# A change to a kernel

A Trainium2 kernel in raw Bass. Each change is traced through the code before it is run; then its result is given, and at the end why.

## The inputs

From the reference program:

~~~python
D_MODEL = 1024
BATCH = 1
SEQ = 2048
DEPTH = 1
DEC_BATCH = 8
DEC_SEQ = 1
PAST_LEN = 4096
PAGE_SIZE = 128
GLA_HEADS = 4
GLA_DV = D_MODEL // 2 // GLA_HEADS
GLA_DK = GLA_DV // 2
GLA_WIDTH = GLA_HEADS * GLA_DV
GLA_KWIDTH = GLA_HEADS * GLA_DK
GLA_RANK = 16
GLA_TAU = 16.0
GLA_CHUNK = 64
SWA_HEADS = 8
SWA_HD = 64
SWA_KV_HEADS = 2
SWA_GROUP = SWA_HEADS // SWA_KV_HEADS
SWA_WIDTH = SWA_HEADS * SWA_HD
SWA_KVWIDTH = SWA_KV_HEADS * SWA_HD
WINDOW = 128
MIX_WIDTH = GLA_WIDTH + SWA_WIDTH
EPS = 1e-6
NEG_INF = -1e30
SPLITS = (GLA_KWIDTH, GLA_KWIDTH, GLA_WIDTH, GLA_WIDTH, GLA_RANK,
          SWA_WIDTH, SWA_KVWIDTH, SWA_KVWIDTH, SWA_WIDTH)
IN_WIDTH = sum(SPLITS)
SPLIT_POINTS = [int(o) for o in np.cumsum(SPLITS)[:-1]]
kernel_name = "hymba_gla_swa_sink_step"
_drawn_inputs = setup_inputs
def setup_inputs(seed: int = 0) -> dict:
    key = jax.random.key(seed)
    ks = jax.random.split(key, 16)
    w_buf = min(WINDOW, PAST_LEN)
    f32 = jnp.float32
    return {
        "x_prompt": jax.random.normal(ks[0], (BATCH, SEQ, D_MODEL), f32),
        "x_sample": jax.random.normal(ks[1], (DEC_BATCH, DEC_SEQ, D_MODEL), f32),
        "state_gla": 0.5 * jax.random.normal(ks[2], (DEPTH, DEC_BATCH, GLA_HEADS, GLA_DK, GLA_DV), f32),
        "cache_win_k": jax.random.normal(ks[3], (DEPTH, DEC_BATCH, w_buf, SWA_KV_HEADS, SWA_HD), f32),
        "cache_win_v": jax.random.normal(ks[4], (DEPTH, DEC_BATCH, w_buf, SWA_KV_HEADS, SWA_HD), f32),
        "norm_in": 1.0 + 0.01 * jax.random.normal(ks[5], (DEPTH, D_MODEL), f32),
        "w_in": jax.random.normal(ks[6], (DEPTH, D_MODEL, IN_WIDTH), f32) * D_MODEL ** -0.5,
        "w_gate_up": jax.random.normal(ks[7], (DEPTH, GLA_RANK, GLA_KWIDTH), f32) * GLA_RANK ** -0.5,
        "b_gate": 0.1 * jax.random.normal(ks[8], (DEPTH, GLA_KWIDTH), f32),
        "gla_norm": 1.0 + 0.01 * jax.random.normal(ks[9], (DEPTH, GLA_DV), f32),
        "attn_sinks": 0.5 * jax.random.normal(ks[10], (DEPTH, SWA_HEADS), f32),
        "w_out": jax.random.normal(ks[11], (DEPTH, MIX_WIDTH, D_MODEL), f32) * MIX_WIDTH ** -0.5,
        "norm_f": 1.0 + 0.01 * jax.random.normal(ks[12], (D_MODEL,), f32),
    }
def setup_inputs(seed=0):
    import zlib
    import numpy as np
    out = dict(_drawn_inputs(seed))
    spreads = {}
    factors = {'norm_in': 3.645, 'gla_norm': 40.334, 'attn_sinks': 64.0, 'norm_f': 33.31}
    for name, (base, spread) in spreads.items():
        noise = np.random.default_rng([zlib.crc32(name.encode()), seed]).standard_normal(out[name].shape)
        drawn = base * np.exp(spread * noise) if base else spread * noise
        out[name] = __import__('jax').numpy.asarray(drawn.astype(out[name].dtype))
    for name, factor in factors.items():
        out[name] = (out[name] * factor).astype(out[name].dtype)
    return out
~~~

## The kernel

This version passes the check below. Parts that the changes do not touch are left out, as marked.

~~~python
from contextlib import ExitStack
import concourse.bass as bass
from concourse import mybir
F32 = mybir.dt.float32
F16 = mybir.dt.float16
BF16 = mybir.dt.bfloat16
I32 = mybir.dt.int32
ALU = mybir.AluOpType
ACT = mybir.ActivationFunctionType
AX = mybir.AxisListType
P = 128
D = 1024
DT = D // P
# ... lines 14 to 18 left out
HG, DK, DV = 4, 64, 128
FT = HG * DK // P
KVH, GRP, HD = 2, 4, 64
RANK = 16
GROUPS = [("gqk", 512), ("sq", 512), ("sklow", 272), ("gv", 512), ("gg", 512), ("sg", 512)]
COL = {}
_c = 0
for _name, _n in GROUPS:
    COL[_name] = _c
    _c += _n
IN_W = _c
OUT_GROUPS = 2
NG = len(GROUPS) + OUT_GROUPS
# ... lines 32 to 38 stand in the diff
P_TOP = float(2 ** 14)
V_UNIT = float(2.0 ** -15)
SCORE_FLOOR = float(2.0 ** -60)
# ... lines 42 to 48 stand in the diff
    def __init__(self, off, j=None):
        self.off, self.j = off, j
        self.p = off % 2
    @property
    def n(self):
        return self.off if self.j is None else self.j * 2 + self.off
    def __add__(self, d):
        return Tile(self.off + d, self.j)
    @property
    def static(self):
        return self.j is None
    @property
    def tokens(self):
        return NS if self.static and self.off == NT else P
    @property
    def sample(self):
        return self.static and self.off == NT
class Events:
    def __init__(self, sem, names):
        self.sem, self.names = sem, names
# ... lines 69 to 73 left out
class Ring:
    def __init__(self, banks, full, freed, order, tail=None, head=None, last=None):
        self.banks, self.full, self.freed, self.order = banks, full, freed, order
# ... lines 77 to 87 left out
    def bank(self, name, t):
        if self._in_head(t):
            return self.banks[self.head.index((name, t.off)) % 2]
        return self.banks[(len(self.order) * t.p + self._index(name, t)) % 2]
# ... lines 92 to 96 left out
    def wait_freed(self, eng, name, t):
# ... lines 98 to 102 left out
        total = sum(1 for _, w in self.order if w == who)
# ... lines 104 to 117 left out
def bcast(ap, axis, n):
    ap = ap.unsqueeze(axis)
    shape = list(ap.shape)
    shape[axis] = n
    return ap.broadcast_to(shape)
def hymba_step_kernel(nc, xT_d, xq_d, xsT_d, xs_d, w_d, gin_d, gout_d, wgu_d, bg_d, sink_d, normf_d, normfT_d,
                      state_d, kcT_d, vc_d, sinks_s_d, ident_d, tri_d, lvl_d, leafscan_d, band_d, older_d, window_d,
                      y_d, ys_d, Sp_d, kp_d, vp_d, Ss_d, ksT_d, vs_d):
    with ExitStack() as ctx:
        def sb(name, shape, dt=F32):
            return ctx.enter_context(nc.sbuf_tensor(name, shape, dt))
        def sem(name):
            return ctx.enter_context(nc.semaphore(name))
# ... lines 131 to 135 left out
        xT = sb("xT", [P, DT, P])
# ... lines 137 to 141 left out
        gv = sb("gla_v", [P, 2, HG * DV])
# ... lines 143 to 149 left out
        vsc = sb("win_v_unscale", [P, 1])
# ... lines 151 to 174 left out
        lsum = sb("decay_sum_leaf", [P, FT, P])
        ogT_hi = sb("ogT_hi", [P, DT, P], F16)
        ogT_lo = sb("ogT_lo", [P, DT, P], F16)
        junk = sb("junk", [P, D], BF16)
        glT = sb("g_lowT", [RANK, P])
        ident = sb("ident", [P, P])
# ... lines 181 to 185 left out
        lvlmask = sb("level_mask", [P, 4, DK])
        leafscan = sb("leaf_scan", [P, 2, P])
        diag = sb("rstd_diag", [P, P])
        gin = sb("norm_in", [P, DT])
        gout = sb("gla_norm", [P, DT])
        wgu = sb("w_gate_up", [RANK, HG * DK])
# ... lines 192 to 200 stand in the diff
        ones = sb("ones", [P, 1])
        xst = sb("x_stat", [P, 2, 8])
        ost = sb("o_stat", [P, 8, HG])
# ... lines 204 to 208 left out
        banks = [ctx.enter_context(nc.psum_tensor(f"bank{i}", [P, 512], F32)) for i in range(8)]
        accS, accG = banks[6], banks[7]
        const_in = sem("const_in")
        w_in_sem = [sem(f"w_staged_{i}") for i in range(4)]
        xT_in = sem("xT_in")
        xq_in = sem("xq_in")
# ... lines 215 to 222 stand in the diff
        w_hi_done = sem("w_hi_done")
        w_lo_done = sem("w_lo_done")
        first_in = sem("first_in")
# ... lines 226 to 228 left out
        pj = Ring(banks[0:2], sem("proj_full"), {"act": sem("proj_freed_act"), "dve": sem("proj_freed_dve")},
                  [("bc", "dve"), ("gqk", "act"), ("sq", "dve"), ("sklow", "dve"), ("gv", "dve"),
                   ("gg", "act"), ("sg", "act")],
                  [("bc", "dve"), ("gqk", "act"), ("sq", "act"), ("sklow", "dve"), ("gv", "dve"), ("low", "act"),
# ... lines 233 to 240 stand in the diff
                        ("y0", "dve"), ("y1", "dve")])
        tr = Ring(banks[4:6], sem("turn_full"), {"act": sem("turn_freed_act"), "dve": sem("turn_freed_dve")},
# ... lines 243 to 250 left out
        act_u = Events(sem("act_norm"), ["ssq", "ln", "exp", "hi"])
        dve_u = Events(sem("dve_norm"), ["ms", "n0", "n1", "rstd", "diag", "lo"])
# ... lines 253 to 255 left out
        pool_w = Events(sem("pool_win"), ["gs"])
# ... lines 257 to 267 left out
        dve_o = Events(sem("dve_out"), ["sg", "amw", "oms", "on0", "on1", "orstd", "gg", "am", "amc", "rsc", "gsc0",
# ... lines 269 to 314 left out
        def w_slice(g, w_in, w_out):
            if g < len(GROUPS):
                return w_in[:, :, COL[GROUPS[g][0]]:COL[GROUPS[g][0]] + GROUPS[g][1]]
            c = (g - len(GROUPS)) * D // OUT_GROUPS
            return w_out[:, :, c:c + D // OUT_GROUPS]
        def group_width(g):
# ... lines 321 to 326 stand in the diff
            s = LEVELS[l]
            b = bsum[:, :, :].rearrange("p f (b c) -> p (f b) c", c=2 * s)
            o = EX[:, l].rearrange("p f (b c) -> p (f b) c", c=2 * s)
            mid = b[:, :, s - 1:s].broadcast_to([P, FT * P // (2 * s), s])
# ... lines 331 to 337 left out
        def _(sp):
            def load_x(t):
                n = t.tokens
                if not (t.static and t.off < 1):
                    dve_u.wait(sp, "lo", t + -1)
                if t.sample:
                    sp.dma_start(xT[:, :, 0:n], xsT_d).then_inc(xT_in, 16)
# ... lines 345 to 349 left out
                src = xs_d if t.sample else xq_d[bass.ds(t.n, 1)].rearrange("a p c -> (a p) c")
                sp.dma_start(xq[0:n, :], src).then_inc(xq_in, 16)
            def load_w(i):
# ... lines 353 to 356 left out
                if before:
                    sp.wait_ge(w_hi_done, 2 * (before[-1] + 1))
# ... lines 359 to 367 left out
            for dst, src in ((gout[:, :], gout_d), (wgu[:, :], wgu_d), (bg[:, :], bg_d), (sink[:, :], sink_d), (normf[:, :], normf_d),
# ... lines 369 to 372 left out
                sp.dma_start(dst, src).then_inc(const_in, 16)
            for i in range(4, NG):
                load_w(i)
            sp.wait_ge(w_lo_done, NG)
# ... lines 377 to 404 left out
            for h in range(HG):
                r, f = DK * (h % 2), h // 2
                sp.dma_start(Sp_d[h], S_bd[r:r + DK, f, h % 2, :]).then_inc(tail_out, 16)
# ... lines 408 to 419 left out
        def _(pe):
# ... lines 421 to 427 left out
            def bc(t):
                n = t.tokens
                pj.wait_free(pe, "bc", t)
                dve_u.wait(pe, "diag", t)
                nc.tensor.matmul(pj.bank("bc", t)[:, 0:n], ones[0:n, :].broadcast_to([n, P]), diag[0:n, 0:n],
                                 start=True, stop=True).then_inc(pj.full, 1)
            def features(t, bank, at_, c0, ntile, step=P):
                n = t.tokens
                for f in range(ntile):
                    c = c0 + f * P
                    mm = split_product(bank[:, at_ + f * step:at_ + f * step + n],
                                       [(w_hi[:, d, c:c + P], w_lo[:, d, c:c + P],
                                         u_hi[:, t.p, d, 0:n], u_lo[:, t.p, d, 0:n]) for d in range(DT)])
                return mm
            def rows(t, bank, at_, c0, width, d0=0, d1=DT):
                n = t.tokens
                return split_product(bank[0:n, at_:at_ + width],
                                     [(u_hi[:, t.p, d, 0:n], u_lo[:, t.p, d, 0:n],
                                       w_hi[:, d, c0:c0 + width], w_lo[:, d, c0:c0 + width]) for d in range(d0, d1)],
                                     start=d0 == 0, stop=d1 == DT)
            def proj_rest(t, name, d0, d1=DT):
# ... lines 449 to 459 stand in the diff
                pj.wait_free(pe, name, t)
# ... lines 461 to 479 stand in the diff
                    mm.then_inc(pj.full, 1)
            def scores(t, pair):
# ... lines 482 to 484 left out
                if pair == 0:
                    pj.wait_freed(pe, "sq", t)
                    pj.wait_freed(pe, "sklow", t)
# ... lines 488 to 506 left out
            def values(t, u):
                if u == 0:
                    if t.static and t.off == 0:
                        pe.wait_ge(z_taken, 1)
                    else:
                        dve_o.wait(pe, "sg", t + -1)
# ... lines 513 to 523 left out
            def turn_low(t):
                tr.wait_free(pe, "glT", t)
                pj.wait_freed(pe, "sklow", t + 1)
# ... lines 527 to 682 left out
            def s_out_proj():
                bank = s_begin("y")
                after(pe, "dve_lo")
                for k in range(DT):
                    c = k * P
                    mm = split_product(bank[:, k * NS:k * NS + NS],
                                       [(wo_hi[:, f, c:c + P], wo_lo[:, f, c:c + P], s_ogh[:, f, :], s_ogl[:, f, :])
# ... lines 690 to 716 stand in the diff
                if not early:
                    proj(nxt, "gqk")
                    scores(t, 0)
                    proj(nxt, "sq")
# ... lines 721 to 727 stand in the diff
                values(t, 1)
# ... lines 729 to 738 stand in the diff
                level_scores(t, "L1", 0)
                values(t, 3)
# ... lines 741 to 755 stand in the diff
                proj_rest(nxt, "sg", 5)
                out_proj(t, 0)
                if not (t.static and t.off + 2 > NT):
                    bc(t + 2)
# ... lines 760 to 762 left out
            proj(S, "gqk")
# ... lines 764 to 803 left out
        def _(act):
# ... lines 805 to 814 left out
            def split_u(t):
                n = t.tokens
                pj.wait_freed(act, "bc", t)
                if not (t.static and t.off < 2):
                    pj.wait_full(act, "sg", t + -2)
                nc.scalar.copy(u_hi[:, t.p, :, 0:n], xT[:, :, 0:n]).then_inc(act_u.sem, 1)
            def take_qk(t):
# ... lines 822 to 825 left out
                nc.scalar.activation(gk[:, t.p, :, 0:n], bank[:, 2:4, 0:n], ACT.Identity,
                                     scale=inv[:, 0:1]).then_inc(pj.freed["act"], 1)
            def take_sq(t):
                n = t.tokens
                pj.wait_full(act, "sq", t)
                bank = pj.bank("sq", t)[:, :].rearrange("p (f c) -> p f c", f=4)
                if t.sample:
                    nc.scalar.activation(s_q[:, :, 0:n], bank[:, :, 0:n], ACT.Identity,
                                         scale=invq[:, 1:2]).then_inc(pj.freed["act"], 1)
                else:
                    nc.scalar.activation(q16[:, t.p, 0], bank, ACT.Identity, scale=V_UNIT).then_inc(act_q.sem, 1)
            def take_gate(t, g):
                n, name = t.tokens, ("gg", "sg")[g]
                pj.wait_full(act, name, t)
                if g == 0 and not (t.static and t.off == 0):
                    tr.wait_full(act, "og1", t + -1)
                nc.scalar.activation(gates[0:n, g * 512:g * 512 + 512], pj.bank(name, t)[0:n, :], ACT.Silu,
                                     scale=inv[0:n, 4 + g:5 + g]).then_inc(pj.freed["act"], 1)
# ... lines 844 to 846 left out
            def first_take_low():
                act.wait_ge(low_turned, 1)
                nc.scalar.copy(glT[:, :], accS[0:RANK, 0:P]).then_inc(low_taken, 1)
# ... lines 850 to 859 left out
            def decays(t):
# ... lines 861 to 865 left out
                nc.scalar.activation(EX[:, S_LEAFQ], EX[:, S_LEAFQ], ACT.Exp, scale=1 / TAU).then_inc(act_g.sem, 1)
                pool_g.wait(act, "D", t)
                dve_g.wait(act, "D", t)
                nc.scalar.activation(EX[:, 0:5], EX[:, 0:5], ACT.Exp, scale=1 / TAU).then_inc(act_g.sem, 1)
# ... lines 870 to 876 left out
            def probs_hi(t, u):
                tr.wait_full(act, f"pt{u}", t)
                if u >= 2:
                    pe_pv.wait(act, f"pv{u - 2}", t)
                elif not (t.static and t.off == 0):
                    pe_pv.wait(act, f"pv{u + 2}", t + -1)
                nc.scalar.activation(PT[:, u % 2, 0, 0], tr.bank(f"pt{u}", t)[:, 0:2 * P].rearrange(
                    "p (h c) -> p h c", h=2), ACT.Identity, scale=P_TOP).then_inc(act_p.sem, 1)
# ... lines 885 to 887 left out
            def take_kst(t):
                tr.wait_full(act, "KST", t)
                nc.scalar.copy(KST[:, :], tr.bank("KST", t)[:, 0:2 * P]).then_inc(tr.freed["act"], 1)
            def head_norm(t):
                n = t.tokens
                pe_o.wait(act, "o", t)
                for h in range(HG):
                    sq_ = nc.scalar.activation(junk[0:n, h * DV:h * DV + DV], accG[0:n, h * DV:h * DV + DV], ACT.Square,
                                               accum_out=ost[0:n, 0, h:h + 1])
# ... lines 897 to 900 left out
                nc.scalar.activation(ost[0:n, 3, :], ost[0:n, 2, :], ACT.Exp, scale=-0.5).then_inc(act_o.sem, 1)
            def take_out(t, g):
# ... lines 903 to 905 left out
                nc.scalar.copy(ogT_hi[:, 4 * g:4 * g + 4, 0:n], bank[:, :, 0:n]).then_inc(act_o.sem, 1)
            def final_norm(t):
                n = t.tokens
                at_ring.wait_freed(act, "y1", t)
                nc.scalar.activation(junk[0:n, :], xres[0:n, :], ACT.Square, accum_out=hst[0:n, 0:1]
                                     ).then_inc(act_o.sem, 1)
                dve_o.wait(act, "hms", t)
# ... lines 913 to 938 stand in the diff
            def s_low():
                pj.wait_full(act, "low", S)
                nc.scalar.copy(glT[:, 0:NS], pj.bank("low", S)[0:RANK, 0:NS]).then_inc(pj.freed["act"], 1)
            def s_take_gates():
                pj.wait_full(act, "gates", S)
                bank = pj.bank("gates", S)[:, 0:DT * NS].rearrange("p (d b) -> p d b", d=DT)
                nc.scalar.activation(s_gates[:, 0:4], bank[:, 0:4], ACT.Silu, scale=inv[:, 4:5])
                nc.scalar.activation(s_gates[:, 4:8], bank[:, 4:8], ACT.Silu, scale=inv[:, 5:6]
                                     ).then_inc(pj.freed["act"], 1)
# ... lines 948 to 963 left out
            def s_rsqrt(x, ln, out, ready, names):
# ... lines 965 to 967 left out
                s_step(out, ln, ACT.Exp, scale=-0.5)
            for dst, src in ((ident[:, :], ident_d), (gin[:, :], gin_d)):
                act.dma_start(dst, src).then_inc(first_in, 16)
# ... lines 971 to 997 stand in the diff
                if early:
                    log_gate(t)
                else:
                    take_qk(nxt)
                probs(t, 0)
# ... lines 1003 to 1017 stand in the diff
                probs(t, 3)
# ... lines 1019 to 1024 stand in the diff
                    square_rows(t + 2)
                head_norm(t)
                log_gate(nxt)
# ... lines 1028 to 1031 left out
                take_gate(nxt, 0)
# ... lines 1033 to 1064 left out
        def _(dve):
            V = nc.vector
            def rsqrt_step(ev, names, a, y0, tmp, y, t, gain=1.0):
                V.tensor_tensor(tmp, y0, y0, ALU.mult).then_inc(ev.sem, 1)
                ev.wait(dve, names[0], t)
                V.scalar_tensor_tensor(out=tmp, in0=tmp, scalar=-0.5 * gain, in1=a, op0=ALU.mult,
                                       op1=ALU.mult).then_inc(ev.sem, 1)
                ev.wait(dve, names[1], t)
                V.scalar_tensor_tensor(out=y, in0=tmp, scalar=1.5 * gain, in1=y0, op0=ALU.add,
                                       op1=ALU.mult).then_inc(ev.sem, 1)
                ev.wait(dve, names[2], t)
            def mean_square(t):
                s = xst[0:t.tokens, t.p]
                act_u.wait(dve, "ssq", t)
                V.tensor_scalar(s[:, 1:2], s[:, 0:1], 1.0 / D, EPS, ALU.mult, ALU.add).then_inc(dve_u.sem, 1)
# ... lines 1080 to 1086 stand in the diff
            def scale_u(t):
# ... lines 1088 to 1095 stand in the diff
                V.tensor_tensor(u_lo[:, t.p, :, 0:n], xT[:, :, 0:n], u_hi[:, t.p, :, 0:n],
                                ALU.subtract).then_inc(dve_u.sem, 1)
            def take_kv(t):
                n = t.tokens
                pj.wait_full(dve, "sklow", t)
                bank = pj.bank("sklow", t)
                if t.sample:
                    V.tensor_scalar(s_knew[:, :], bank[:, 0:n], inv[:, 2:3], None, ALU.mult)
                    V.tensor_scalar(s_vnew, bank[0:n, P:2 * P], inv[0:n, 2:3], None, ALU.mult)
                else:
                    k = k16[:, t.p]
                    V.tensor_scalar(k[:, 0, P:2 * P], bank[:, 0:P], V_UNIT, None, ALU.mult).then_inc(dve_k.sem, 1)
                    V.tensor_scalar(vf[:, t.p, :], bank[:, P:2 * P], V_UNIT, None, ALU.mult)
                    if t.static and t.off == NT - 1:
                        V.tensor_scalar(k_last, bank[:, 0:P], inv[:, 2:3], None, ALU.mult)
                    dve_k.wait(dve, "kh", t)
                    V.scalar_tensor_tensor(out=k[:, 1, P:2 * P], in0=bank[:, 0:P], scalar=V_UNIT,
                                           in1=k[:, 0, P:2 * P], op0=ALU.mult, op1=ALU.subtract)
                V.tensor_scalar(glow[0:n, t.p, :], bank[0:n, 2 * P:2 * P + RANK], inv[0:n, 2:3], None,
                                ALU.mult).then_inc(pj.freed["dve"], 1)
            def split_v(t):
                v = v16[:, t.p]
                pj.wait_freed(dve, "sklow", t)
                V.tensor_copy(v[:, 0], vf[:, t.p])
                V.tensor_tensor(vdiff[:, :], vf[:, 1 - t.p], vf[:, t.p], ALU.subtract).then_inc(dve_v.sem, 1)
                dve_v.wait(dve, "vd", t)
                V.tensor_tensor(v[:, 1], vf[:, t.p], v[:, 0], ALU.subtract)
                V.tensor_copy(v[:, 2], vdiff[:, :]).then_inc(dve_v.sem, 1)
                dve_v.wait(dve, "vh", t)
                V.tensor_tensor(v[:, 3], vdiff[:, :], v[:, 2], ALU.subtract).then_inc(dve_v.sem, 1)
            def take_sq(t):
                act_q.wait(dve, "qh", t)
                V.scalar_tensor_tensor(out=q16[:, t.p, 1], in0=pj.bank("sq", t)[:, :].rearrange(
                    "p (f c) -> p f c", f=GRP), scalar=V_UNIT, in1=q16[:, t.p, 0], op0=ALU.mult, op1=ALU.subtract
                                       ).then_inc(pj.freed["dve"], 1)
            def take_gv(t):
                n = t.tokens
                pj.wait_full(dve, "gv", t)
                V.tensor_scalar(gv[0:n, t.p, :], pj.bank("gv", t)[0:n, :], inv[0:n, 3:4], None,
                                ALU.mult).then_inc(pj.freed["dve"], 1)
            def take_z(t):
# ... lines 1137 to 1140 left out
                z.then_inc(tr.freed["dve"], 1)
# ... lines 1142 to 1264 left out
            def mean_heads(t):
                o = ost[0:t.tokens]
                act_o.wait(dve, "oss", t)
                V.tensor_scalar(o[:, 1, :], o[:, 0, :], 1.0 / DV, EPS, ALU.mult, ALU.add).then_inc(dve_o.sem, 1)
            def gate_gla(t):
# ... lines 1270 to 1273 left out
                pj.wait_freed(dve, "gg", t)
                for h in range(HG):
                    g = gates[0:n, h * DV:h * DV + DV]
                    gg = V.scalar_tensor_tensor(out=g, in0=accG[0:n, h * DV:h * DV + DV], scalar=o[:, 5, h:h + 1],
                                                in1=g, op0=ALU.mult, op1=ALU.mult)
                gg.then_inc(dve_o.sem, 1)
            def scale_rows(t):
                n = t.tokens
                a = amax[0:n]
                dve_o.wait(dve, "gg", t)
# ... lines 1284 to 1296 left out
            def take_out(t, g):
                n = t.tokens
                act_o.wait(dve, f"hi{g}", t)
                bank = tr.bank(f"og{g}", t)[:, :].rearrange("p (f c) -> p f c", f=4)
                V.tensor_tensor(ogT_lo[:, 4 * g:4 * g + 4, 0:n], bank[:, :, 0:n], ogT_hi[:, 4 * g:4 * g + 4, 0:n],
                                ALU.subtract).then_inc(tr.freed["dve"], 1)
            def residual(t, groups=range(OUT_GROUPS)):
# ... lines 1304 to 1306 left out
                for g in groups:
                    at_ring.wait_full(dve, f"y{g}", t)
                    x = xres[0:n, g * 512:g * 512 + 512]
                    V.scalar_tensor_tensor(out=x, in0=at_ring.bank(f"y{g}", t)[0:n, :], scalar=isc[0:n, g:g + 1],
                                           in1=x, op0=ALU.mult, op1=ALU.add).then_inc(at_ring.freed["dve"], 1)
            def final_norm(t):
# ... lines 1313 to 1315 left out
                V.tensor_scalar(h[:, 1:2], h[:, 0:1], 1.0 / D, EPS, ALU.mult, ALU.add).then_inc(dve_o.sem, 1)
                act_o.wait(dve, "hexp", t)
# ... lines 1318 to 1365 stand in the diff
                    lo.then_inc(w_lo_done, 1)
            S = Tile(NT)
            def s_done(ins):
                ins.then_inc(smp["dve"].sem, 1)
            def s_freed(ins):
                ins.then_inc(pj.freed["dve"], 1)
# ... lines 1372 to 1465 left out
            def s_split_out():
                after(dve, "dve_gg")
                pj.wait_freed(dve, "pv", S)
                s_done(V.tensor_reduce(s_am[:, 0, :], s_og.rearrange("p d b -> p b d"), AX.X, ALU.max,
                                       apply_absolute_value=True))
# ... lines 1471 to 1483 left out
            def s_residual():
# ... lines 1485 to 1490 left out
                half = DT // OUT_GROUPS
# ... lines 1492 to 1502 left out
            def s_final_norm():
                after(dve, "act_hexp")
                rsqrt_step(smp["dve"], ["hn0", "hn1", "hr"], s_hn[:, 1, :], s_hn[:, 3, :], s_hn[:, 4, :],
                           s_hn[:, 5, :], Tile(0))
                s_done(V.tensor_tensor(s_y, s_y, bcast(s_hn[:, 5, :], 1, DT), ALU.mult))
                after(dve, "dve_hn")
                s_done(V.tensor_tensor(s_y, s_y, bcast(normfT[:, :], 2, NS), ALU.mult))
            V.memset(ones[:, :], 1.0).then_inc(ones_set, 1)
            V.memset(k16[:, 0, :, 0:P], 0.0)
# ... lines 1512 to 1524 stand in the diff
                    first_take_z()
# ... lines 1526 to 1548 stand in the diff
                    V.tensor_scalar(nsig[:, :], invq[:, 1:2], inv[:, 2:3], -1.0 / (V_UNIT * V_UNIT), ALU.mult, ALU.mult
                                    ).then_inc(scored, 1)
                    dve.wait_ge(scored, 1)
# ... lines 1552 to 1570 stand in the diff
                    row_max(t, 1)
                if not early:
                    take_sq(nxt)
                take_pt(t, 0)
                take_pt(t, 1)
# ... lines 1576 to 1581 stand in the diff
                if not early:
                    take_kv(nxt)
# ... lines 1584 to 1587 left out
                if not early:
# ... lines 1589 to 1681 left out
def _columns():
    import numpy as np
    heads = np.concatenate([np.arange(HD) + HD * (GRP * kv + f) for f in range(GRP) for kv in range(KVH)])
    gq, gk, gv, gg, low, sq, sk, sv, sg = np.split(
        np.arange(IN_W), np.cumsum([256, 256, 512, 512, 16, 512, 128, 128]))
    return [np.concatenate([gq, gk]), sq[heads], np.concatenate([sk, sv, low]), gv, gg, sg[heads]], heads
def kernel(**inputs):
# ... lines 1689 to 1697 left out
    rows = lambda w: w.reshape(DT, P, -1).transpose(1, 0, 2).reshape(P, -1)
    half = D // OUT_GROUPS
# ... lines 1700 to 1760 left out
~~~

## The check

Each version is built for the chip and then run in the instruction-level simulator with its race detector on. The run must end, and the outputs must be finite and agree with the reference within bounds. A version can fail by a data race, a semaphore race, a deadlock, NaN or inf, wrong values, a read of memory that it has not written, or a refusal by the build. The simulator fills memory that was never written with NaN and refuses most reads of bytes that still belong to an earlier tile. The race detector takes semaphore waits and drains, with what follows from them, as order. Queue order serves between TensorE's matmuls and transposes, except in the row-tile case below; on another engine it does not order a compute instruction's write after an earlier compute instruction's read, whatever the distance. It also counts as data races, when nothing orders them, two engines on one PSUM bank and 32-partition quadrant, reads included; two matmuls from different row tiles of one tiling mode into one bank and quadrant; and two Pool instructions in which different Q7 cores both read or both write the same 16 partitions, the cores being counted from each operand's start partition. A wait on an engine's compute instruction covers its earlier compute instructions. Most reads of SBUF or PSUM bytes last written under another tensor's name are refused, padding included.

## Change 1, to the kernel above

~~~diff
--- before.py
+++ after.py
@@ -32,7 +32,7 @@
 LEVELS = (64, 32, 16, 8)
 LEAF = 8
 LEAF_FLOOR = -20.0
-U_SCALE = float(2 ** 10)
+U_TOP = float(2 ** 10)
 W_TOP = float(2 ** 15)
 EXP_ONE = float(2 ** 23)
 O_TOP = float(2 ** 14)
@@ -42,7 +42,6 @@
 LOG_EXP_SET = "natural_log_exp_and_others"
 PREP = [2, 0, 1, 3, 4, 5, 6, 7]
 STAGE_OF = [2, 3, 1, 0, 2, 3, 1, 0]
-SUM_ROWS = 4
 DVE_LEVELS = 2
 S_LEVEL, S_STATE, S_LEAFK, S_INTER, S_LEAFQ = 0, 4, 5, 6, 7
 class Tile:
@@ -192,9 +191,10 @@
         bg = sb("b_gate", [P, FT])
         sink = sb("sinks", [P, 8])
         nsink = sb("neg_sinks", [P, 8])
-        wabs = sb("w_abs", [P, 2, DT])
-        wsq = sb("w_squares", [P, 2, DT])
         wcol = sb("w_col", [P, 4])
+        gcol = sb("gain_col", [P, 4])
+        gsq = sb("gain_squares", [P, DT])
+        ugain = sb("u_gain", [P, DT])
         gs = sb("w_scale", [P, 2, DT])
         inv = sb("inv_scale", [P, NG])
         invq = sb("inv_scale_q", [P, 2])
@@ -215,8 +215,11 @@
         xres_in = sem("xres_in")
         y_out = sem("y_out")
         tail_out = sem("tail_out")
-        w_square_sum = sem("w_square_sum_done")
-        w_row = sem("w_row_bound_done")
+        gain = sem("gain_squares_summed")
+        gain_dve = sem("gain_dve_steps")
+        gain_bound = sem("gain_bound_done")
+        w_gram = sem("w_gram_done")
+        w_row = sem("w_squares_summed")
         w_bound = sem("w_bound_done")
         w_scaled = sem("w_scale_done")
         w_dve = sem("w_dve_steps")
@@ -233,8 +236,8 @@
                    ("gates", "act"), ("z", "dve"), ("kt", "dve"), ("kv0", "dve"), ("kv1", "dve"), ("sc0", "dve"),
                    ("sc1", "dve"), ("kv2", "dve"), ("kv3", "dve"), ("pT", "dve"), ("pv", "dve"), ("o", "dve"),
                    ("ss", "dve"), ("y", "dve"), ("hs", "dve")],
-                  [("bc", 0), ("sklow", 0), ("bc", 1), ("gqk", 0), ("sklow", 1), ("gqk", 1), ("sq", 0), ("sq", 1),
-                   ("gv", 0), ("gv", 1), ("gg", 0), ("sg", 0), ("gg", 1), ("sg", 1)])
+                  [("bc", 0), ("sklow", 0), ("gqk", 0), ("bc", 1), ("sq", 0), ("sklow", 1), ("gv", 0), ("gqk", 1),
+                   ("sq", 1), ("gv", 1), ("gg", 0), ("sg", 0), ("gg", 1), ("sg", 1)])
         at_ring = Ring(banks[2:4], sem("attn_full"), {"act": sem("attn_freed_act"), "dve": sem("attn_freed_dve")},
                        [("s0", "dve"), ("s1", "dve"), ("s2", "dve"), ("s3", "dve"),
                         ("leaf0", "dve"), ("leaf1", "dve"), ("L1", "dve"), ("L2", "dve"),
@@ -321,6 +324,8 @@
             return GROUPS[g][1] if g < len(GROUPS) else D // OUT_GROUPS
         def staged(i):
             return stage[STAGE_OF[i]][:, 0:DT * group_width(PREP[i])].rearrange("p (d c) -> p d c", d=DT)
+        def gram_at(i):
+            return accG[:, P * (1 + i % 3):P * (2 + i % 3)]
         def wait_staged(eng, i):
             eng.wait_ge(w_in_sem[STAGE_OF[i]], 16 * (STAGE_OF[:i].count(STAGE_OF[i]) + 1))
         def level_differences(E, l):
@@ -449,11 +454,29 @@
                 mm = rows(t, pj.bank(name, t), 0, COL[name], 512, d0, d1)
                 if d1 == DT:
                     mm.then_inc(pj.full, 1)
+            def gain_sum():
+                pe.wait_ge(gain, 1)
+                nc.tensor.matmul(accG[:, NG:NG + 1], ones[:, :].broadcast_to([P, P]), gcol[:, 0:1],
+                                 start=True, stop=True).then_inc(gain_bound, 1)
+            def gram(i):
+                wait_staged(pe, i)
+                if i >= 3:
+                    pe.wait_ge(w_row, i - 2)
+                n = group_width(PREP[i])
+                top = staged(i).bitcast(BF16).rearrange("p d (c two) -> p d c two", two=2)[:, :, :, 1]
+                out = gram_at(i)
+                blocks = [(c, min(P, n - c)) for c in range(0, n, P)]
+                blocks = blocks[:1] + blocks[:1:-1] + blocks[1:2]
+                for d in range(DT):
+                    for c, w in blocks:
+                        mm = nc.tensor.matmul(out[0:w, 0:w], top[:, d, c:c + w], top[:, d, c:c + w],
+                                              start=d == 0 and c == 0, stop=d == DT - 1 and (c, w) == blocks[-1])
+                mm.then_inc(w_gram, 1)
             def bound(i):
                 pe.wait_ge(w_row, i + 1)
                 nc.tensor.matmul(accG[:, i:i + 1], ones[:, :].broadcast_to([P, P]), wcol[:, 0:1],
                                  start=True, stop=True).then_inc(w_bound, 1)
-            def proj(t, name, d1=DT, halfway=None):
+            def proj(t, name, d1=DT, between={}):
                 if t.static and t.off <= 1:
                     i = PREP.index([g for g, _ in GROUPS].index(name))
                     pe.wait_ge(w_lo_done, i + 1)
@@ -461,19 +484,15 @@
                 dve_u.wait(pe, "lo", t)
                 bank = pj.bank(name, t)
                 if name in ("gqk", "sq"):
-                    mm = features(t, bank, 0, COL[name], 2)
-                    if halfway is not None:
-                        bound(halfway)
-                    mm = features(t, bank, 2 * P, COL[name] + 2 * P, 2)
+                    for f in range(4):
+                        mm = features(t, bank, f * P, COL[name] + f * P, 1)
+                        for step, i in between.get(f, ()):
+                            step(i)
                 elif name == "gates":
                     mm = features(t, bank, 0, COL["gg"], DT, step=NS)
                 elif name == "sklow":
                     features(t, bank, 0, COL[name], 1)
                     mm = rows(t, bank, P, COL[name] + P, P + RANK)
-                elif halfway is not None:
-                    rows(t, bank, 0, COL[name], 512, 0, DT // 2)
-                    bound(halfway)
-                    mm = rows(t, bank, 0, COL[name], 512, DT // 2, DT)
                 else:
                     mm = rows(t, bank, 0, COL[name], 512, 0, d1)
                 if d1 == DT:
@@ -690,27 +709,31 @@
                                         for f in range(DT)])
                 mm.then_inc(pj.full, 1)
             pe.wait_ge(ones_set, 1)
+            gain_sum()
             bc(Tile(0))
+            gram(0)
             bound(0)
+            gram(1)
             bound(1)
             proj(Tile(0), "sklow")
+            gram(2)
+            bound(2)
+            proj(Tile(0), "gqk")
             bc(Tile(1))
-            bound(2)
-            proj(Tile(0), "gqk", halfway=3)
+            gram(3)
+            proj(Tile(0), "sq", between={0: [(bound, 3)], 1: [(gram, 4)], 2: [(bound, 4)]})
             proj(Tile(1), "sklow")
-            proj(Tile(1), "gqk")
-            proj(Tile(0), "sq", halfway=4)
-            proj(Tile(1), "sq")
+            gram(5)
+            proj(Tile(0), "gv", 2)
             bound(5)
-            proj(Tile(0), "gv")
+            proj_rest(Tile(0), "gv", 2)
             first_turn_low()
-            proj(Tile(1), "gv")
-            bound(6)
-            proj(Tile(0), "gg")
+            gram(6)
+            proj(Tile(1), "gqk", between={0: [(bound, 6)], 1: [(gram, 7)], 2: [(bound, 7)]})
             pe.wait_ge(init, 1)
             first_gate_up()
             scores(Tile(0), 0)
-            proj(Tile(0), "sg", halfway=7)
+            proj(Tile(1), "sq")
             def body(t):
                 nxt = t + 1
                 early = t.static and t.off == 0
@@ -721,7 +744,9 @@
                 turn_probs(t, 0)
                 turn_probs(t, 1)
                 scores(t, 1)
-                if not early:
+                if early:
+                    proj(nxt, "gv")
+                else:
                     proj(nxt, "sklow")
                     proj(nxt, "gv", 4)
                 values(t, 0)
@@ -729,10 +754,10 @@
                 turn_probs(t, 2)
                 turn_probs(t, 3)
                 if early:
-                    proj(nxt, "gg", 3)
+                    proj(t, "gg")
                 leaf_scores(t)
                 if early:
-                    proj_rest(nxt, "gg", 3, 6)
+                    proj(t, "sg")
                 else:
                     proj_rest(nxt, "gv", 4)
                 values(t, 2)
@@ -741,15 +766,11 @@
                 level_scores(t, "L2", 2)
                 turn_keys(t)
                 turn_low(t)
-                if early:
-                    proj_rest(nxt, "gg", 6)
-                else:
-                    proj(nxt, "gg", 3)
+                proj(nxt, "gg", 3)
                 gate_up(t)
                 gla_out(t)
                 state_update(t)
-                if not early:
-                    proj_rest(nxt, "gg", 3)
+                proj_rest(nxt, "gg", 3)
                 proj(nxt, "sg", 5)
                 turn_out(t, 0)
                 turn_out(t, 1)
@@ -913,26 +934,18 @@
                 nc.scalar.activation(hst[0:n, 2:3], hst[0:n, 1:2], ACT.Ln).then_inc(act_o.sem, 1)
                 act_o.wait(act, "hln", t)
                 nc.scalar.activation(hst[0:n, 3:4], hst[0:n, 2:3], ACT.Exp, scale=-0.5).then_inc(act_o.sem, 1)
-            def sum_w(i):
-                wait_staged(act, i)
-                if i >= 1:
-                    act.wait_ge(w_square_sum, i)
-                src, n = staged(i), group_width(PREP[i])
-                unread = [w.rearrange("p d c -> p (d c)").bitcast(BF16)[:, 0:n]
-                          for w in (ogT_hi[:, 0:4], ogT_hi[:, 4:8], ogT_lo[:, 0:4], ogT_lo[:, 4:8])]
-                for d in range(SUM_ROWS, DT):
-                    a = nc.scalar.activation(unread[d - SUM_ROWS], src[:, d], ACT.Square,
-                                             accum_out=wabs[:, i % 2, d:d + 1])
-                a.then_inc(w_square_sum, 1)
             def hi_w(i):
                 act.wait_ge(w_scaled, i + 1)
                 if i == len(GROUPS):
                     act.wait_ge(w_lo_done, i - 1)
                 src, hi = staged(i), w_slice(PREP[i], w_hi, wo_hi)
-                for d in range(DT):
-                    h = nc.scalar.activation(hi[:, d], src[:, d], ACT.Identity, scale=gs[:, i % 2, d:d + 1])
-                    if d % 4 == 3:
-                        h.then_inc(w_hi_done, 1)
+                for half in (slice(0, 4), slice(4, DT)):
+                    if PREP[i] < len(GROUPS):
+                        h = nc.scalar.activation(hi[:, half], src[:, half], ACT.Identity, scale=gs[:, i % 2, 0:1])
+                    else:
+                        for d in range(DT)[half]:
+                            h = nc.scalar.activation(hi[:, d], src[:, d], ACT.Identity, scale=gs[:, i % 2, d:d + 1])
+                    h.then_inc(w_hi_done, 1)
             S = Tile(NT)
             def s_step(out, x, fn, **kw):
                 nc.scalar.activation(out, x, fn, **kw).then_inc(smp["act"].sem, 1)
@@ -971,27 +984,21 @@
             nc.scalar.preload_act_table_set(LOG_EXP_SET)
             square_rows(Tile(0))
             norm_rows(Tile(0))
-            sum_w(0)
             split_u(Tile(0))
-            sum_w(1)
             for i in range(NG):
-                if i == 6:
-                    first_take_low()
                 hi_w(i)
-                if i == 1:
-                    split_u(Tile(1))
-                if i + 2 < NG:
-                    sum_w(i + 2)
-                if i == 0:
+                if i == 2:
                     square_rows(Tile(1))
                     norm_rows(Tile(1))
-                if i == 2:
+                    split_u(Tile(1))
                     take_qk(Tile(0))
-                if i == 3:
+                if i == 4:
+                    take_sq(Tile(0))
+                if i == 5:
+                    first_take_low()
+                if i == 6:
                     take_qk(Tile(1))
-                    take_sq(Tile(0))
-                if i == 4:
-                    take_sq(Tile(1))
+            take_sq(Tile(1))
             def body(t):
                 nxt = t + 1
                 early = t.static and t.off == 0
@@ -1003,15 +1010,10 @@
                 probs(t, 1)
                 if early:
                     act.wait_ge(w_lo_done, NG)
-                    probs_hi(t, 0)
-                    probs_hi(t, 1)
-                    take_gate(t, 0)
-                    take_gate(t, 1)
-                    nc.scalar.preload_act_table_set(LOG_EXP_SET)
                 else:
                     take_sq(nxt)
-                    probs_hi(t, 0)
-                    probs_hi(t, 1)
+                probs_hi(t, 0)
+                probs_hi(t, 1)
                 if early:
                     decays(t)
                 probs(t, 2)
@@ -1019,6 +1021,10 @@
                 probs_hi(t, 2)
                 probs_hi(t, 3)
                 sink_term(t)
+                if early:
+                    take_gate(t, 0)
+                    take_gate(t, 1)
+                    nc.scalar.preload_act_table_set(LOG_EXP_SET)
                 take_kst(t)
                 take_low(t)
                 if not (t.static and t.off + 2 > NT):
@@ -1080,7 +1086,7 @@
             def norm_x(t):
                 n, s = t.tokens, xst[0:t.tokens, t.p]
                 act_u.wait(dve, "exp", t)
-                rsqrt_step(dve_u, ["n0", "n1", "rstd"], s[:, 1:2], s[:, 3:4], s[:, 4:5], s[:, 5:6], t, U_SCALE)
+                rsqrt_step(dve_u, ["n0", "n1", "rstd"], s[:, 1:2], s[:, 3:4], s[:, 4:5], s[:, 5:6], t)
                 if not (t.static and t.off == 0):
                     pj.wait_full(dve, "bc", t + -1)
                 V.tensor_scalar(diag[0:n, 0:n], ident[0:n, 0:n], s[:, 5:6], None, ALU.mult).then_inc(dve_u.sem, 1)
@@ -1088,8 +1094,10 @@
                 n = t.tokens
                 dve.wait_ge(xT_in, (t.n + 1) * 16)
                 pj.wait_full(dve, "bc", t)
-                V.tensor_tensor(xT[:, :, 0:n], xT[:, :, 0:n], bcast(pj.bank("bc", t)[:, 0:n], 1, DT),
-                                ALU.mult).then_inc(pj.freed["dve"], 1)
+                for d in range(DT):
+                    u = V.scalar_tensor_tensor(out=xT[:, d, 0:n], in0=xT[:, d, 0:n], scalar=ugain[:, d:d + 1],
+                                               in1=pj.bank("bc", t)[:, 0:n], op0=ALU.mult, op1=ALU.mult)
+                u.then_inc(pj.freed["dve"], 1)
             def split_u(t):
                 n = t.tokens
                 act_u.wait(dve, "hi", t)
@@ -1318,48 +1326,54 @@
                 rsqrt_step(dve_o, ["hn0", "hn1", "hr"], h[:, 1:2], h[:, 3:4], h[:, 4:5], h[:, 5:6], t)
                 V.scalar_tensor_tensor(out=xres[0:n, :], in0=xres[0:n, :], scalar=h[:, 5:6], in1=normf[0:n, :],
                                        op0=ALU.mult, op1=ALU.mult).then_inc(dve_o.sem, 1)
-            def w_gain(g):
-                return (gin if g < len(GROUPS) else gout)[:, :]
-            def row_bound(i):
-                s, m, n = i % 2, SUM_ROWS, group_width(PREP[i])
+            def gain_squares():
+                V.tensor_tensor(gsq[:, :], gin[:, :], gin[:, :], ALU.mult).then_inc(gain_dve, 1)
+                dve.wait_ge(gain_dve, 1)
+                V.tensor_reduce(gcol[:, 0:1], gsq[:, :], AX.X, ALU.add).then_inc(gain, 1)
+            def power_steps(total, col, done, n0):
+                half_exp, unscale, scale = (col[:, k:k + 1].bitcast(I32) for k in (1, 2, 3))
+                V.tensor_scalar(half_exp, total.bitcast(I32), 24, None, ALU.logical_shift_right).then_inc(done, 1)
+                dve.wait_ge(done, n0 + 1)
+                V.tensor_scalar(scale, half_exp, -EXP_ONE, 189 * EXP_ONE, ALU.mult, ALU.add)
+                V.tensor_scalar(unscale, half_exp, EXP_ONE, 65 * EXP_ONE, ALU.mult, ALU.add).then_inc(done, 1)
+                dve.wait_ge(done, n0 + 2)
+            def gain_scale():
+                dve.wait_ge(gain_bound, 1)
+                power_steps(accG[:, NG:NG + 1], gcol, gain_dve, 1)
+                V.tensor_scalar(ugain[:, :], gin[:, :], gcol[:, 3:4], U_TOP, ALU.mult, ALU.mult).then_inc(gain_dve, 1)
+                dve.wait_ge(gain_dve, 4)
+            def square_sum(i):
                 if i >= 1:
-                    dve.wait_ge(w_scaled, i)
-                wait_staged(dve, i)
-                V.tensor_reduce(wabs[:, s, 0:SUM_ROWS], staged(i)[:, 0:SUM_ROWS], AX.X, ALU.max,
-                                apply_absolute_value=True).then_inc(w_dve, 1)
-                dve.wait_ge(w_dve, 5 * i + 1)
-                dve.wait_ge(w_square_sum, i + 1)
-                V.tensor_tensor(wabs[:, s, :], wabs[:, s, :], w_gain(PREP[i]), ALU.mult).then_inc(w_dve, 1)
-                dve.wait_ge(w_dve, 5 * i + 2)
-                V.scalar_tensor_tensor(out=wsq[:, s, 0:m], in0=wabs[:, s, 0:m], scalar=float(n), in1=wabs[:, s, 0:m],
-                                       op0=ALU.mult, op1=ALU.mult)
-                V.tensor_tensor(wsq[:, s, m:DT], wabs[:, s, m:DT], w_gain(PREP[i])[:, m:DT], ALU.mult
-                                ).then_inc(w_dve, 1)
-                dve.wait_ge(w_dve, 5 * i + 3)
-                V.tensor_reduce(wcol[:, 0:1], wsq[:, s, :], AX.X, ALU.add).then_inc(w_row, 1)
+                    dve.wait_ge(w_row, i)
+                    dve.wait_ge(w_bound, i)
+                dve.wait_ge(w_gram, i + 1)
+                V.tensor_tensor_reduce(lsum[:, 0, :], gram_at(i), ident[:, :], 1.0, 0.0, ALU.mult, ALU.add,
+                                       wcol[:, 0:1]).then_inc(w_row, 1)
             def scale_w(i):
                 g = PREP[i]
                 dve.wait_ge(w_bound, i + 1)
-                half_exp, unscale, scale = (wcol[:, k:k + 1].bitcast(I32) for k in (1, 2, 3))
-                V.tensor_scalar(half_exp, accG[:, i:i + 1].bitcast(I32), 24, None, ALU.logical_shift_right
-                                ).then_inc(w_dve, 1)
-                dve.wait_ge(w_dve, 5 * i + 4)
-                V.tensor_scalar(scale, half_exp, -EXP_ONE, 189 * EXP_ONE, ALU.mult, ALU.add)
-                V.tensor_scalar(unscale, half_exp, EXP_ONE, 65 * EXP_ONE, ALU.mult, ALU.add).then_inc(w_dve, 1)
-                dve.wait_ge(w_dve, 5 * i + 5)
-                V.tensor_scalar(gs[:, i % 2, :], w_gain(g), wcol[:, 3:4], W_TOP, ALU.mult, ALU.mult
-                                ).then_inc(w_scaled, 1)
-                c = 1.0 / W_TOP / (U_SCALE if g < len(GROUPS) else 1.0)
-                V.tensor_scalar(inv[:, g:g + 1], wcol[:, 2:3], c, None, ALU.mult)
-                if g == 2:
-                    V.tensor_scalar(vsc[:, :], wcol[:, 2:3], c / (V_UNIT * P_TOP), None, ALU.mult)
-                if g < 2:
-                    V.tensor_scalar(invq[:, g:g + 1], wcol[:, 2:3], c * DK ** -0.5, None, ALU.mult)
+                power_steps(accG[:, i:i + 1], wcol, w_dve, 2 * i)
+                if g < len(GROUPS):
+                    V.tensor_scalar(gs[:, i % 2, 0:1], wcol[:, 3:4], W_TOP, None, ALU.mult).then_inc(w_scaled, 1)
+                    c, unit = 1.0 / W_TOP / U_TOP, gcol[:, 2:3]
+                    V.tensor_scalar(inv[:, g:g + 1], wcol[:, 2:3], c, unit, ALU.mult, ALU.mult)
+                    if g == 2:
+                        V.tensor_scalar(vsc[:, :], wcol[:, 2:3], c / (V_UNIT * P_TOP), unit, ALU.mult, ALU.mult)
+                    if g < 2:
+                        V.tensor_scalar(invq[:, g:g + 1], wcol[:, 2:3], c * DK ** -0.5, unit, ALU.mult, ALU.mult)
+                else:
+                    V.tensor_scalar(gs[:, i % 2, :], gout[:, :], wcol[:, 3:4], W_TOP, ALU.mult, ALU.mult
+                                    ).then_inc(w_scaled, 1)
+                    V.tensor_scalar(inv[:, g:g + 1], wcol[:, 2:3], 1.0 / W_TOP, None, ALU.mult)
             def lo_w(i, half):
                 dve.wait_ge(w_hi_done, 2 * i + half + 1)
-                for d in (range(4), range(4, DT))[half]:
+                rows = [slice(d, d + 1) for d in range(4 * half, 4 * half + 4)]
+                if PREP[i] < len(GROUPS):
+                    rows = [slice(4 * half, 4 * half + 4)]
+                for d in rows:
+                    k = d.start if len(rows) > 1 else 0
                     lo = V.scalar_tensor_tensor(out=w_slice(PREP[i], w_lo, wo_lo)[:, d], in0=staged(i)[:, d],
-                                                scalar=gs[:, i % 2, d:d + 1],
+                                                scalar=gs[:, i % 2, k:k + 1],
                                                 in1=w_slice(PREP[i], w_hi, wo_hi)[:, d],
                                                 op0=ALU.mult, op1=ALU.subtract)
                 if half:
@@ -1512,13 +1526,15 @@
             V.memset(vf[:, 1, :], 0.0)
             V.memset(S_bd[:, :, :, :], 0.0)
             dve.wait_ge(first_in, 16 * 2)
+            gain_squares()
+            gain_scale()
             mean_square(Tile(0))
             norm_x(Tile(0))
             scale_u(Tile(0))
-            row_bound(0)
+            square_sum(0)
+            scale_w(0)
             split_u(Tile(0))
-            scale_w(0)
-            row_bound(1)
+            square_sum(1)
             for i in range(NG):
                 if i == NG - 1:
                     dve.wait_ge(w_lo_done, i)
@@ -1526,23 +1542,29 @@
                     row_max(Tile(0), 0)
                     row_max(Tile(0), 1)
                 lo_w(i, 0)
-                if i + 1 < NG:
-                    scale_w(i + 1)
-                lo_w(i, 1)
                 if i == 0:
+                    scale_w(1)
+                if i == 2:
+                    lo_w(2, 1)
                     mean_square(Tile(1))
                     norm_x(Tile(1))
+                    scale_u(Tile(1))
+                if 1 <= i < NG - 1:
+                    square_sum(i + 1)
+                    scale_w(i + 1)
+                if i == 2:
+                    split_u(Tile(1))
+                else:
+                    lo_w(i, 1)
                 if i == 1:
-                    split_u(Tile(1))
-                if i == 2:
+                    take_kv(Tile(0))
+                    split_v(Tile(0))
+                if i == 4:
+                    take_sq(Tile(0))
                     take_kv(Tile(1))
                     split_v(Tile(1))
-                if i + 2 < NG:
-                    row_bound(i + 2)
-                if i == 0:
-                    take_kv(Tile(0))
-                    split_v(Tile(0))
-                    scale_u(Tile(1))
+                if i == 5:
+                    take_gv(Tile(0))
                 if i == 3:
                     dve.wait_ge(const_in, 16 * 13)
                     V.tensor_copy(older16[:, :], window[:, :])
@@ -1552,19 +1574,13 @@
                     V.tensor_scalar(nsig[:, :], nsig[:, :], -SCORE_FLOOR, None, ALU.min)
                     V.tensor_scalar(s_sink[:, 1:2], s_sink[:, 0:1], -1.0, None, ALU.mult)
                     V.tensor_scalar(nsink[:, :], sink[:, :], -1.0, None, ALU.mult).then_inc(init, 1)
-                if i == 3:
-                    take_sq(Tile(0))
-                if i == 4:
-                    take_sq(Tile(1))
-                    take_gv(Tile(0))
-                if i == 5:
-                    take_gv(Tile(1))
             dve.wait_ge(w_lo_done, NG)
             V.memset(QE, 0.0).then_inc(init, 1)
             def body(t):
                 nxt = t + 1
                 early = t.static and t.off == 0
                 if early:
+                    take_sq(nxt)
                     sums(t)
                 else:
                     row_max(t, 0)
@@ -1576,6 +1592,7 @@
                 row_max(t, 2)
                 row_max(t, 3)
                 if early:
+                    take_gv(nxt)
                     dve.wait_ge(init, 2)
                     factors(t)
                 take_pt(t, 2)
~~~

### Trace

**Step 1: the diff in order.**
- Constants: `U_SCALE` becomes `U_TOP`; `SUM_ROWS` goes.
- Buffers: `wabs`, `wsq` go; `gcol` [P,4], `gsq` [P,8], `ugain` [P,8] come, so growth is small.
- Semaphores: `w_square_sum` goes; `gain`, `gain_dve`, `gain_bound`, `w_gram` come; `w_row` changes meaning.
- The `pj` head order is permuted.
- `gram_at(i)` is columns 128(1+i%3) to 128(2+i%3) of `accG`, which is `banks[7]`.
- PE: `gain_sum` (`accG` column 8), `gram(i)`, `proj(..., between)`, and a new prologue and first `body`.
- ACT: `sum_w` goes; `hi_w` works by halves; the prologue and gates move.
- DVE: `scale_u` per row with `ugain`; `row_bound` becomes `square_sum`; `power_steps` is shared; `scale_w`, `lo_w` and the loop are reordered.

**Step 2: the gain path.** `gain_squares()` follows `dve.wait_ge(first_in, 16 * 2)`, so `gin` and `ident` are in. It writes `gsq`, waits `gain_dve` 1, reduces into `gcol[:, 0:1]` and increments `gain`. PE waits `gain` 1, writes `accG[:, 8:9]` and increments `gain_bound`. `gain_scale` waits for it. `power_steps(..., gain_dve, 1)` waits 2 and 3, then `ugain` makes 4, which is waited for. Every byte of `gcol` columns 1 to 3 is written before it is read.

PE's next matmul into bank 7 is in `gram(0)`, after `bc(Tile(0))`. That `bc` waits "diag", which DVE increments after `gain_scale`. The read of column 8 is therefore finished before `gram(0)` writes the bank.

**Step 3: accumulation inside `gram`.** For n=512, `blocks[:1] + blocks[:1:-1] + blocks[1:2]` gives c = 0, 384, 256, 128. For n=272 it gives (0,128), (256,16), (128,128). `start` is set only at d=0, c=0, which covers 128 by 128. The 16-wide block then adds into bits already set, and the full-size last block carries `stop`. The whole group is issued with no `bound` inside it, so no other `start=True` clears its bits (the Trainium skill's PSUM page says such a clear covers the whole bank). The 1.0-weighted sum against `ident` takes the diagonal. Both matmul operands are the same bf16 view of the staged f32, the high halves, so dtypes agree and the approximation only sets a power-of-two scale.

**Step 4: `gram(i)` against the DVE reads of `accG`.** Does anything order PE's next `gram` after the DVE read of the previous `bound`? First trip:
- PE: `gram(0)` → `w_gram` 1.
- DVE `square_sum(0)`: `dve.wait_ge(w_gram, 1)`, reads `gram_at(0)`, increments `w_row` to 1.
- PE `bound(0)`: `pe.wait_ge(w_row, 1)`, writes `accG[:, 0:1]`, increments `w_bound` to 1.
- DVE `scale_w(0)`: `dve.wait_ge(w_bound, 1)`, then `power_steps(accG[:, 0:1], wcol, w_dve, 0)`, whose first instruction reads PSUM bank 7, all 128 partitions.
- PE, directly after `bound(0)`: `gram(1)`. Its waits are `wait_staged(pe, 1)`, which is `w_in_sem[3]` at 16, a DMA semaphore, and `if i >= 3`, which is not taken.

So `gram(1)` writes `accG[:, 256:384]`, all four quadrants of bank 7, with no wait on `w_dve` or `w_scaled`. The DVE read starts only after `bound(0)` has completed, and PE's next instruction is that write. The columns are disjoint (0 against 256 to 383), but the bank and quadrants are the same. The Trainium skill's PSUM page says a TensorE write and a VectorE read of one bank and quadrant collide even at disjoint columns, and that guarding must go by bank and quadrant.

Could the staging DMA supply the order? `STAGE_OF[1]` is 3, a first load, and only its arrival is waited for; it says nothing of DVE. Could `w_row` 1 cover it? That increment is on `square_sum(0)`, which comes before `scale_w(0)` in DVE order, and a wait covers earlier instructions only. The pair stays unordered on every schedule.

**Step 5: how the old form avoided it.** Previously PE touched this bank in the prologue only through `bound(i)`, which waits `w_row` i+1; the matching `row_bound(i)` follows `scale_w(i-1)` on DVE and began with `dve.wait_ge(w_scaled, i)`. The new `gram` is a bank-7 writer without such a wait; its `w_row, i - 2` protects only the reused column slot.

**Step 6: later trips.** Here the gap is not universal.
- `gram(2)`: preceded by `proj(Tile(0), "sklow")`, waiting `w_lo_done` 1. That increment is on `lo_w(0, 1)`, after `scale_w(1)` in the DVE loop. Ordered.
- `gram(3)`: preceded by `bc(Tile(1))`, waiting "diag" of tile 1, made at i=2 after `scale_w(2)` at i=1. Ordered.
- `gram(4)`: follows `bound(3)` with one feature block between and no wait on DVE after it; `pe.wait_ge(w_row, 2)` is old. It is unordered with `scale_w(3)`'s read, the same fault again.
- `gram(7)` has the same shape after `bound(6)`.

**Step 7: deadlock check on the prologue.** PE's order bc0, sklow0, gqk0, bc1, sq0, sklow1, gv0, gqk1, sq1, then gv1, gg0, sg0, gg1, sg1 in `body`, equals the new `pj` head. sklow0 needs `w_lo_done` 1, met by `lo_w(0, 1)` after `scale_w(1)`, which needs `bound(1)`, already earlier on PE. bc1 needs sklow0 freed (`take_kv` at i=1) and the tile-1 diag, fed by ACT's `norm_rows(Tile(1))` after `hi_w(2)`, which needs `scale_w(2)` at i=1. `scale_w(3)` at i=2 needs `bound(3)` inside sq0, which needs `w_lo_done` 3; `lo_w(2, 1)` is placed before it. No cycle shows in the printed lines.

**Step 8: operand legality.** `tensor_tensor_reduce` has one PSUM and one SBUF tensor input, which the vector rules allow; `scale_u` also has a single PSUM input and an SBUF pointer scalar. `lsum[:, 0, :]` is only a sink here. The accepted argument order of `tensor_tensor_reduce` is not visible in any printed line, a small remaining doubt about the build.

**Step 9: forecast.** The collision of `gram(1)` with `scale_w(0)`'s read of `accG[:, 0:1]` is certain to be unordered and comes in the first microseconds; `gram(4)` and `gram(7)` repeat it. Nothing printed shows an earlier failure. The expected outcome is a data race by PSUM bank conflict on bank 7.

Verdict before the run: it fails with a data race (chance of passing: 8 in 100).

### Result

The version failed with a data race.

~~~text
PsumBankConflict: PSUM bank conflict (core 0): PE WRITE(bank7) and the earlier DVE READ(bank7) both use PSUM bank 7, partitions 0-31, and nothing orders them: the earlier instruction is DVE instruction #26 and engine PE is only synchronized with DVE instructions through #25.
Prior Instruction I-11350 : DVE TensorScalarPtr wait:S[w_bound_done]>=1 out=[dt.int32@w_col_set+1:[[4, 128], [1, 1]]] in=[dt.int32@bank7_set:[[512, 128], [1, 1]], 24] op0=AluOpType.logical_shift_right reverse0=False op1=AluOpType.bypass reverse1=False apply_transpose=False is_tensor_scalar_addr=False is_scalar_tensor_tensor=False is_tensor_tensor_scan=False negate_second_output=False  update:S[w_dve_steps]++1
Current Instruction I-274 :  PE Matmult wait:S[w_staged_3]>=16 out=[dt.float32@bank7_set+256:[[512, 128], [1, 128]]] in=[dt.bfloat16@w_out_lo_set+1:[[8192, 128], [2, 128]], dt.bfloat16@w_out_lo_set+1:[[8192, 128], [2, 128]]] start_tensor_calc=True stop_tensor_calc=False tile_size=(128, 128) tile_position=(0, 0) 
  Fil
~~~

## Trying a fix

Step 4 found this: prior I-11350 is `scale_w(0)` reading bank 7 under `w_bound_done` 1; current I-274 is `gram(1)`, waiting only `w_staged_3`. `gram(i)` needs `w_dve` at 2i-1. Separately, step 7 missed a cycle: `bound(5)` waits behind Tile 0's "gv".

~~~diff
--- before.py
+++ after.py
@@ -461,4 +461,6 @@
             def gram(i):
                 wait_staged(pe, i)
+                if i >= 1:
+                    pe.wait_ge(w_dve, 2 * i - 1)
                 if i >= 3:
                     pe.wait_ge(w_row, i - 2)
@@ -725,6 +727,6 @@
             proj(Tile(1), "sklow")
             gram(5)
+            bound(5)
             proj(Tile(0), "gv", 2)
-            bound(5)
             proj_rest(Tile(0), "gv", 2)
             first_turn_low()
~~~

`power_steps` reads the bank only in its first instruction, whose increment makes `w_dve` 2i-1 for `scale_w(i-1)`; grams 4 and 7 are covered too. Tile 0's "gv" reuses the bank of "sq", freed by `take_sq` after `scale_w(5)`, which needs `bound(5)`: hence the swap. Recounting the other prologue waits gives no cycle. Left-out lines and faults further on remain the risk. Chance of passing: 71 in 100.

The patched version passed the check.

The pass confirms the pair: the patched version clears the race detector without deadlock; it was not run on a chip. It cures the fault. The new wait also covers grams 2 and 3, which were already ordered. Given up: two row groups of "gv" between `gram(5)` and `bound(5)`. No run tested the swap alone, and "step 7 missed a cycle" rests on the left-out body of `wait_free`, so likely. No further place shows.

## Why change 1 failed

The rule comes from the check's text and the Trainium skill's PSUM page: two engines may not use one PSUM bank and 32-partition quadrant unordered, even at disjoint columns. Before the change the prologue's repeated PE writer of bank 7 was `bound(i)`, whose wait on `w_row` also covered the previous `scale_w` read.

The page calls overlapping accesses a `PSUM_COLLISION` with wrong data, so a run on a chip could end in that error with wrong data if they overlap in time; that was not run.

The second fault, likely a deadlock, has its own rule: a ring entry's freeing may not stand behind work that waits for something queued after the entry that needs the freed bank.

The trace in hindsight. Step 4 decided it, and the message names its pair. Step 7 is likely wrong with "No cycle shows in the printed lines". In the head order sq0 is entry 4 and gv0 entry 6, the same bank. gv0 needs sq0 freed by DVE `take_sq(Tile(0))`, placed at i == 4 after `scale_w(5)`, which waits for `bound(5)`, behind gv0 on PE. That is a likely deadlock (not run; the body of `wait_free` is left out); the patched version issues `bound(5)` first. Step 6 leaves out `gram(5)`, which is also unordered with `scale_w(4)`: the freeing and the tile-1 "lo" that sklow1 waits for come at i=2, while `scale_w(4)` runs at i=3. The wait on `w_dve` covers it. Step 1 is wrong with "so growth is small": `wabs` and `wsq` held 32 fp32 values per partition and the three new buffers hold 20, so the total shrinks; the outcome does not turn on it. The run settles the build doubt of step 8.

To carry over. When new matmuls go into a PSUM bank that also holds small results another engine reads, check that a wait, direct or through other waits, orders them after that read, going by bank and quadrant, not by column. When ring entries are reordered, check that no freeing stands behind a wait on work queued after the entry that reuses the freed bank.
